# A change to a kernel

A Trainium2 kernel in raw Bass. Each change is traced through the code before it is run; then its result is given, and at the end why.

## The inputs

From the reference program:

~~~python
D_MODEL = 1024
BATCH = 1
SEQ = 512
DEPTH = 2
DEC_BATCH = 8
DEC_SEQ = 16
PAST_LEN = 256
CHUNK = 64
EPS = 1e-6
N_EVEN = (DEPTH + 1) // 2
N_ODD = DEPTH // 2
A_HEADS = 4
A_DK = 128
A_DV = 128
A_KW = A_HEADS * A_DK
A_VW = A_HEADS * A_DV
B_HEADS = 4
B_DK = 128
B_DV = 128
B_KW = B_HEADS * B_DK
B_VW = B_HEADS * B_DV
ROPE_BASE = 10000.0
IN0_WIDTH = 2 * A_KW + 2 * A_VW + 2 * B_KW + 2 * B_VW
MIX_WIDTH = A_VW + B_VW
C_HEADS = 4
C_INNER = 2 * D_MODEL
C_DH = C_INNER // C_HEADS
C_CONV = 4
C_BLOCK = 4
C_NBLK = C_INNER // C_BLOCK
D_FF = -(-8 * D_MODEL // (3 * 256)) * 256
kernel_name = 'hybrid_hgrn2_retnet_mlstm_stream_step'
_drawn_inputs = setup_inputs
def setup_inputs(seed: int = 0) -> dict:
    key = jax.random.key(seed)
    ks = iter(jax.random.split(key, 48))
    f32 = jnp.float32
    nrm = lambda shape, scale: scale * jax.random.normal(next(ks), shape, f32)
    gain = lambda shape: 1.0 + 0.05 * jax.random.normal(next(ks), shape, f32)
    return {
        'x_prompt': nrm((BATCH, SEQ, D_MODEL), 1.0),
        'x_sample': nrm((DEC_BATCH, DEC_SEQ, D_MODEL), 1.0),
        'state_hgrn': nrm((N_EVEN, DEC_BATCH, A_HEADS, A_DK, A_DV), 0.5),
        'state_ret': nrm((N_EVEN, DEC_BATCH, B_HEADS, B_DK, B_DV), 0.5),
        'state_mlstm_c': nrm((N_ODD, DEC_BATCH, C_HEADS, C_DH, C_DH), 0.1),
        'state_mlstm_n': nrm((N_ODD, DEC_BATCH, C_HEADS, C_DH), 0.1),
        'state_mlstm_m': nrm((N_ODD, DEC_BATCH, C_HEADS), 1.0),
        'state_conv': nrm((N_ODD, DEC_BATCH, C_CONV - 1, C_INNER), 1.0),
        'norm_mix': gain((DEPTH, D_MODEL)),
        'norm_ffn': gain((DEPTH, D_MODEL)),
        'norm_final': gain((D_MODEL,)),
        'w_in0': nrm((N_EVEN, D_MODEL, IN0_WIDTH), D_MODEL ** -0.5),
        'lb_logits': nrm((N_EVEN + 1, A_KW), 0.5),
        'hgrn_norm': gain((N_EVEN, A_DV)),
        'ret_norm': gain((N_EVEN, B_DV)),
        'w_out0': nrm((N_EVEN, MIX_WIDTH, D_MODEL), MIX_WIDTH ** -0.5),
        'w_up1': nrm((N_ODD, D_MODEL, 2 * C_INNER), D_MODEL ** -0.5),
        'conv_w': nrm((N_ODD, C_CONV, C_INNER), C_CONV ** -0.5),
        'conv_b': nrm((N_ODD, C_INNER), 0.02),
        'w_q1': nrm((N_ODD, C_NBLK, C_BLOCK, C_BLOCK), C_BLOCK ** -0.5),
        'w_k1': nrm((N_ODD, C_NBLK, C_BLOCK, C_BLOCK), C_BLOCK ** -0.5),
        'w_v1': nrm((N_ODD, C_NBLK, C_BLOCK, C_BLOCK), C_BLOCK ** -0.5),
        'w_ig': nrm((N_ODD, 3 * C_INNER, C_HEADS), (3 * C_INNER) ** -0.5),
        'b_ig': nrm((N_ODD, C_HEADS), 0.1),
        'w_fg': nrm((N_ODD, 3 * C_INNER, C_HEADS), (3 * C_INNER) ** -0.5),
        'b_fg': jnp.linspace(3.0, 6.0, C_HEADS, dtype=f32)[None, :] + nrm((N_ODD, C_HEADS), 0.1),
        'mlstm_norm': gain((N_ODD, C_DH)),
        'mlstm_skip': gain((N_ODD, C_INNER)),
        'w_down1': nrm((N_ODD, C_INNER, D_MODEL), C_INNER ** -0.5),
        'w_ffn_gate': nrm((DEPTH, D_MODEL, D_FF), D_MODEL ** -0.5),
        'w_ffn_up': nrm((DEPTH, D_MODEL, D_FF), D_MODEL ** -0.5),
        'w_ffn_down': nrm((DEPTH, D_FF, D_MODEL), D_FF ** -0.5),
    }
def setup_inputs(seed=0):
    import zlib
    import numpy as np
    out = dict(_drawn_inputs(seed))
    spreads = {}
    factors = {'mlstm_norm': 2.968, 'mlstm_skip': 4.634}
    for name, (base, spread) in spreads.items():
        noise = np.random.default_rng([zlib.crc32(name.encode()), seed]).standard_normal(out[name].shape)
        drawn = base * np.exp(spread * noise) if base else spread * noise
        out[name] = __import__('jax').numpy.asarray(drawn.astype(out[name].dtype))
    for name, factor in factors.items():
        out[name] = (out[name] * factor).astype(out[name].dtype)
    return out
~~~

## The kernel

This version passes the check below. Parts that the changes do not touch are left out, as marked.

~~~python
from contextlib import ExitStack
import concourse.bass as bass
from concourse import mybir
F32 = mybir.dt.float32
F32R = mybir.dt.float32r
U8 = mybir.dt.uint8
ACT = mybir.ActivationFunctionType
ALU = mybir.AluOpType
P = 128
D = 1024
SEQ, NB, TS = 512, 8, 16
NP = SEQ // P
T = SEQ + NB * TS
HT = T // 2
KD = D // P
H = 4
FF_PARTS = (16, 6)
CI = 16
KH = 4
DH = KH * P
NCONV = 4
GW = 32
XS = NCONV - 1 + TS
XW = NCONV - 1 + SEQ + NB * XS
# ... lines 25 to 31 left out
FF_UNITS = sum(2 * f + 8 * (2 if f > 8 else 1) for f in FF_PARTS)
U_FF0 = U_OUT0 + 8
U_UP1 = U_FF0 + FF_UNITS
U_DN1 = U_UP1 + 32
U_FF1 = U_DN1 + 16
N_UNITS = U_FF1 + FF_UNITS
PAR = {}
# ... lines 39 to 44 left out
CON = {}
# ... lines 46 to 51 left out
class Steps:
    def __init__(self, sem, names, base=0):
        self.sem, self.names, self.n, self.base = sem, {x: i + 1 for i, x in enumerate(names)}, len(names), base
    def at(self, name, r=0):
        return r * self.n + self.base + self.names[name]
    def rounds(self, r):
        return r * self.n + self.base
def trunk(nc, io):
    ctx = ExitStack()
    with ctx:
        sem = lambda name: ctx.enter_context(nc.semaphore(name))
        top = [16512]
        def sb(name, shape, dt=F32, at=None):
            n = mybir.dt.size(dt)
            for x in shape[1:]:
                n *= x
            n = (n + 31) // 32 * 32
            if at is None:
                off = top[0]
                top[0] += n
            else:
                off = at[0]
                at[0] += n
            assert top[0] <= 229312, (name, top[0])
            return nc.alloc_sbuf_tensor_at(name, shape, dt, offset=off)
        xT = sb("xT", [P, KD, T])
        at_h = top[0]
# ... lines 79 to 81 left out
        wraw = [sb(f"wraw{s}", [P, KD, P]) for s in range(2)]
        whi, wlo = zip(*[(sb(f"whi{s}", [P, KD, P], F32R), sb(f"wlo{s}", [P, KD, P], F32R)) for s in range(2)])
        at_a = top[0]
        ah = sb("ah", [P, CI, T], F32R)
        top[0] = at_a + CI * XW * 4
        al = sb("al", [P, CI, T], F32R)
# ... lines 88 to 127 left out
        psd = [ctx.enter_context(nc.psum_tensor(f"psd{s}", [P, 2, 512], F32)) for s in range(2)]
        psm = ctx.enter_context(nc.psum_tensor("psm", [P, 4, 512], F32))
        w_loaded = [sem(f"w_loaded{s}") for s in range(2)]
        w_taken = sem("w_taken")
        w_high = sem("w_high")
        w_split = sem("w_split")
        pe_unit = sem("pe_unit")
        evac = [sem(f"evac{s}") for s in range(2)]
# ... lines 136 to 145 left out
        def pe_dense(pe, n, g, hi, lo, k0=0, nk=8, first=True, last=True, ready=None, between=None,
                     ks=None, more=False, ready_high=None):
            ks = list(range(nk)) if ks is None else ks
            (nc_, ne), (gc, ge) = n, g
            slot, pair = nc_ % 2, gc % 2
            pe.wait_ge(w_split, nc_ + 2 * ne + 1)
            if first and not (isinstance(ge, int) and gc + 2 * ge < 2):
                pe.wait_ge(evac[pair], gc // 2 + ge)
            for k in ks:
                if ready_high is not None:
                    pe.wait_ge(*ready_high(k))
                elif ready is not None:
                    pe.wait_ge(*ready(k))
                x0, x1 = halves(hi, k0 + k)
                l0, l1 = halves(lo, k0 + k)
                wh, wl = whi[slot][:, k, :], wlo[slot][:, k, :]
                o0, o1 = psd[pair][:, 0, 0:HT], psd[pair][:, 1, 0:HT]
                st, en = first and k == ks[0], last and not more and k == ks[-1]
                pe.matmul(o0, wh, x0, start=st, stop=False)
                pe.matmul(o1, wh, x1, start=st, stop=False)
                if ready_high is not None:
                    pe.wait_ge(*ready(k))
                pe.matmul(o0, wh, l0, start=False, stop=False)
                pe.matmul(o1, wh, l1, start=False, stop=False)
                pe.matmul(o0, wl, x0, start=False, stop=en)
                mm = pe.matmul(o1, wl, x1, start=False, stop=en)
                if k == nk // 2 - 1 and between is not None:
                    between()
            if not more:
                mm.then_inc(pe_unit, 1)
        class Norm:
# ... lines 177 to 205 left out
            def begin(self, v):
                v.memset(nacc[:], 0.0).then_inc(self.acc_done, 1)
            def add(self, v, k, s):
                if isinstance(k, int) and k == KD - 1:
                    return
                v.wait_ge(self.sq_done, k + 1)
                v.wait_ge(self.acc_done, k + 1)
                v.tensor_tensor(nacc[:], nacc[:], sq[s][:], ALU.add).then_inc(self.acc_done, 1)
# ... lines 214 to 240 left out
            def ready(self, k):
                return self.lo_done[k % 2], k // 2 + 1
            def pe(self, p):
# ... lines 244 to 250 left out
                last = sq[(KD - 1) % 2]
# ... lines 252 to 261 left out
        G_DN1 = G_UP1 + 32
# ... lines 263 to 271 left out
        norm3 = Norm("n3", PAR["ffn"] + 8, G_N3, U_FF1, lambda k: left(G_DN1 + k))
# ... lines 273 to 390 left out
        def in0_unit(pe, h, j, between=None, **ready):
# ... lines 392 to 598 left out
        kept = sem("kept")
        x1, h1, r1 = [16512], [at_h], [at_m]
        xp = sb("xp", [P, CI, XW], at=[at_a])
        xc = sb("xc", [P, CI, T], at=[at_a + CI * XW * 4])
        qkp = sb("mqk", [P, 2, KH, T], at=h1)
        tv = sb("mtv", [P, 2, NP + 1, DH], at=h1)
        qT, kT, ktok, vtok = qkp[:, 0], qkp[:, 1], tv[:, 0], tv[:, 1]
# ... lines 606 to 623 left out
        cst = sb("cst", [P, CI, NB, NCONV - 1], at=r2)
        cpo = sb("cpo", [P, CI, NCONV - 1], at=r2)
        gt = sb("gt", [P, CI, 8], at=r2)
        gC = sb("gC", [P, CI, GW], at=r2)
        gX = sb("gX", [P, CI, GW], at=r2)
        gsel = sb("gsel", [P, GW], at=r2)
        wgx = sb("wgx", [P, 3, CI, 4, 8], at=r2)
        assert r2[0] <= 229312, r2[0]
# ... lines 632 to 634 left out
        assert x1[0] <= at_h
        r3, x3, q3 = [r1[0]], [16512], [at_w]
        Cp = sb("Cp", [P, KH, DH], at=r3)
        ztp = sb("ztp", [P, KH, SEQ], at=x3)
        blk = [sb(f"blk{s}", [P, 3, P], at=x3) for s in range(2)]
        zts = sb("zts", [P, KH, T - SEQ], at=x3)
        em = sb("em", [P, T], at=x3)
        rs = sb("rs", [P, T], at=x3)
        assert x3[0] <= at_h
        Cs = {x: sb(f"Cs{x}", [P, NB // 2, DH], at=q3) for x in "ABC"}
# ... lines 645 to 651 stand in the diff
        qz = sb("qz", [P, 2, KH, P], at=r3)
        rt = sb("rt", [P, KH, P], at=r3)
        sqs = sb("sqs", [P, KH, P], at=r3)
        xs = sb("xs", [P, KH, P], at=r3)
        assert r3[0] <= 229312, r3[0]
        flat = lambda p: p.rearrange("p a c -> p (a c)")
        pD = [flat(psd[s][:, :, :]) for s in range(2)]
        pM = [flat(psm[:, 2 * s:2 * s + 2, :]) for s in range(2)]
        B = [psd[0][:, 0, :], psd[0][:, 1, :], psd[1][:, 0, :], psd[1][:, 1, :]]
        U = [B[2], B[3], bank[2], bank[3]]
        off_at = lambda c: T + P * sum(NP - 1 - i for i in range(c))
        tiles5 = range(NP + 1)
# ... lines 664 to 669 stand in the diff
                self.pad = sem("m_pad")
                self.conv = sem("m_conv")
                self.xc = sem("m_xc")
                self.zsil = sem("m_zsil")
# ... lines 674 to 677 left out
                self.gS = Steps(sem("m_gS"), ["pre", "abs", "exp", "ln", "E", "W", "a"])
# ... lines 679 to 681 left out
                self.P = Steps(sem("m_P"), [(x, k) for k in kts for x in ("qk", "v", "tk")]
                               + ["rM", "rW", "rE", "sc", "off"] + [("num", f) for f in kts] + ["den"]
# ... lines 684 to 687 left out
                self.V = Steps(sem("m_V"), [(x, k) for k in kts for x in ("v", "x")]
# ... lines 689 to 691 left out
                               + [x for u in units for x in ({0: ["qn", "nsd"], 1: ["nP", "nS", "dmax", "dmaxS"],
                                  3: [("xc", k) for k in kts]}.get(u, [])
                                  + [("C", u, j) for j in kts])])
                self.S = Steps(sem("m_S"), [(x, k) for k in kts for x in ("k", "x", "q", "tk")]
                               + ["em", "exp"] + [("off", i) for i in range(NOFF)] + ["qz0", "qz1"]
                               + [("num", f) for f in kts] + ["dn", "dnS", "D", "DS", ("Cp", 0)]
                               + [("sq", k) for k in kts] + [("Cp", 1), ("Cp", 2), "lnv", "rs", ("Cp", 3), "rt"])
                self.G = Steps(sem("m_G"), [("h", k) for k in range(1, KH)] + [("s", k) for k in range(1, KH)] + ["sD"])
                self.PT = Steps(sem("m_PT"), ["tok", "sumS", "varS"])
                self.VT = Steps(sem("m_VT"), [("ln", k) for k in kts] + [("sk", 0), ("sk", 1), "xcS", ("sk", 2), ("sk", 3)]
                                + [("lnS", k) for k in kts] + [("skS", k) for k in kts])
                self.ST = Steps(sem("m_ST"), ["numS", "sqS", "lnvS", "rsS"] + [("hi", k) for k in kts] + ["hiS"])
                self.GT = Steps(sem("m_GT"), [("z", k) for k in kts] + [("lo", k) for k in kts] + ["zS", "loS"])
                self.B = sem("m_B")
                self.X = sem("m_X")
                self.qz0 = sem("m_qz0")
                self.cin = {x: sem(f"m_cin{x}") for x in "ABCDEF"}
# ... lines 709 to 720 stand in the diff
                dst = xp[:, bass.ds(2 * i + s, 1), :].rearrange("p a c -> p (a c)")
                src = psd[g % 2]
                a.activation(dst[:, NCONV - 1:NCONV - 1 + HT], src[:, 0, 0:HT], ACT.Copy)
                a.activation(dst[:, NCONV - 1 + HT:NCONV - 1 + SEQ], src[:, 1, 0:SEQ - HT], ACT.Copy)
                a.activation(streams(dst, NCONV - 1, TS), src[:, 1, SEQ - HT:HT].rearrange("p (b c) -> p b c", c=TS),
                             ACT.Copy).then_inc(evac[g % 2], 1)
            def silu_x(self, a, ft, s):
                a.wait_ge(self.conv, 4 * ft + 4)
                a.activation(xc[:, bass.ds(ft, 1), :].rearrange("p a c -> p (a c)"), cv[s][:], ACT.Silu)\
                    .then_inc(self.xc, 1)
            def conv_tile(self, v, ft, s, later):
                g = G_UP1 + s
                if later:
                    v.wait_ge(self.xc, ft - 1)
                v.wait_ge(evac[g % 2], g // 2 + (ft - s) // 2 + 1 if isinstance(ft, int) else g // 2 + self.i + 1)
                src = xp[:, bass.ds(ft, 1), :].rearrange("p a c -> p (a c)")
                out = (cv[s][:, 0:SEQ], cv[s][:, SEQ:T].rearrange("p (b c) -> p b c", c=TS))
                for tap in range(NCONV):
                    w = par[:, bass.ds(PAR["convw"] + CI * tap + ft, 1)]
                    part = (src[:, tap:tap + SEQ], streams(src, tap, TS))
                    if tap:
                        v.wait_ge(self.conv, 4 * ft + tap)
                    for n in range(2):
# ... lines 744 to 746 left out
                        else:
                            ins = v.scalar_tensor_tensor(out[n], part[n], w, out[n], ALU.mult, ALU.add)
                    ins.then_inc(self.conv, 1)
            def act(self, a):
                a.wait_ge(norm2.v_done, KD)
                a.dma_start(io["x_kept"], xT[:]).then_inc(kept, 16)
# ... lines 753 to 756 left out
                a.dma_start(cst[:], io["conv"]).then_inc(self.w_in, 16)
                a.dma_start(wqkv[:], io["wqkv"]).then_inc(self.w_in, 16)
                a.dma_start(wgx[:], io["wgx"]).then_inc(self.w_in, 16)
                a.dma_start(gsm[:], io["gsm"]).then_inc(self.w_in, 16)
                a.dma_start(nS[:], io["st_n"]).then_inc(self.w_in, 16)
                for s in range(2):
                    self.evac_x(a, 0, s)
                    if s:
                        self.silu_x(a, 0, 0)
                with a.Fori(1, CI // 2) as i:
# ... lines 767 to 773 stand in the diff
                    if not (isinstance(i, int) and i == 0):
                        a.wait_ge(self.zst[s], 16 * i)
                    a.activation(two(zb[s][:]), psd[g % 2][:, :, 0:HT], ACT.Silu).then_inc(evac[g % 2], 1)
                    a.wait_ge(evac[g % 2], g // 2 + i + 1)
                    a.dma_start(io["z_kept"][bass.ds(2 * i + s, 1)].rearrange("a p c -> p (a c)"), zb[s][:])\
# ... lines 779 to 784 stand in the diff
                P_, V_, S_ = self.gP, self.gV, self.gS
                ln_exp_set(a)
                a.wait_ge(P_.sem, P_.at("gate"))
                a.activation(pre[:], pM[0][:, 0:T], ACT.Copy).then_inc(S_.sem, 1)
# ... lines 789 to 822 left out
            def fold(self, v):
# ... lines 824 to 837 left out
                for dst, xs in ((gC, (0, 1)), (gX, (2,))):
                    for x in xs:
                        for o in range(4):
                            w = wqkv[:, x, :, o:o + 1].broadcast_to([P, CI, 8])
                            first = x == xs[0] and o == 0
# ... lines 843 to 845 left out
            def vec(self, v):
# ... lines 847 to 861 left out
                first = lambda r: st(r)[:, :, 0:1]
# ... lines 863 to 952 left out
                    pe.wait_ge(V_.sem, V_.at(("C", NB - 1, KH - 1), h - 1))
# ... lines 954 to 980 left out
                pe.wait_ge(self.V.sem, self.V.at(("C", NB - 1, KH - 1), h))
# ... lines 982 to 989 left out
            def pe_tail_var(self, pe, h):
                pe.wait_ge(self.ST.sem, self.ST.at("sqS", h))
                for k in range(KH):
                    pe.matmul(bank[2][:, P:2 * P], ones, sqs[:, k, :], start=(k == 0), stop=False)
                pe.matmul(bank[2][:, P:2 * P], ones, att[:, SEQ:T], start=False, stop=True).then_inc(self.PT.sem, 1)
# ... lines 995 to 1013 left out
                    pe.wait_ge(*((V_.sem, V_.at(("C", u - 1, j), h)) if u else (S_.sem, S_.at(("num", j), h))))
                    pe.matmul(U[j], ktok[32 * j:32 * (j + 1), NP, tt(k)], vm[par_][32 * j:32 * (j + 1), :], start=True,
                              stop=True).then_inc(P_.sem, 1)
            def pe_head(self, pe, h):
# ... lines 1018 to 1043 left out
                off = (bank[0][:, 0:3 * P], bank[1][:, 0:2 * P], bank[0][:, 3 * P:4 * P])
# ... lines 1045 to 1057 left out
                pe.wait_ge(S_.sem, S_.at(("off", NOFF - 1), h))
                part = [att[:, off_at(c):off_at(c + 1)] for c in range(NP - 1)]
# ... lines 1060 to 1068 left out
                pe.wait_ge(S_.sem, S_.at("qz1", h))
# ... lines 1070 to 1080 left out
                        pe.wait_ge(V_.sem, V_.at(("xc", KH - 1), h))
# ... lines 1082 to 1088 left out
                pe.wait_ge(V_.sem, V_.at("qn", h))
# ... lines 1090 to 1105 left out
                    pe.wait_ge(S_.sem, S_.at(("Cp", k - 2), h))
# ... lines 1107 to 1119 left out
            def vec_head(self, v, h):
# ... lines 1121 to 1167 left out
                if h:
                    self.vec_skip_s(v, h - 1)
                for u in range(NB):
                    self.vec_beside(v, h, u)
# ... lines 1172 to 1178 stand in the diff
                ns = nS[:, h, :, :]
                if u == 0:
                    v.tensor_tensor(rt[:].rearrange("p k (b c) -> p k b c", c=TS),
                                    qT[:, :, SEQ:T].rearrange("p k (b c) -> p k b c", c=TS),
                                    ns.unsqueeze(3).broadcast_to([P, KH, NB, TS]), ALU.mult).then_inc(V_.sem, 1)
                    v.wait_ge(V_.sem, V_.at("qn", h))
                    v.tensor_tensor(ns, ns, dec[:, NP:NP + NB].unsqueeze(1).broadcast_to([P, KH, NB]), ALU.mult)\
                        .then_inc(V_.sem, 1)
                elif u == 1:
# ... lines 1188 to 1190 left out
                    v.tensor_tensor(ns, ns, bank[0][:, 2 * P:2 * P + KH * NB].rearrange("p (k b) -> p k b", b=NB), ALU.add)\
                        .then_inc(V_.sem, 1)
                    for c0, c1 in ((0, SEQ), (SEQ, T)):
                        v.scalar_tensor_tensor(att[:, c0:c1], em[:, c0:c1], LARGE, att[:, c0:c1], ALU.min, ALU.max)\
# ... lines 1195 to 1206 left out
            def vec_skip(self, v, h, ks):
                for k in ks:
                    ft = KH * h + k
                    v.wait_ge(self.VT.sem, self.VT.at(("ln", k), h))
                    v.scalar_tensor_tensor(xc[:, ft, 0:SEQ], xc[:, ft, 0:SEQ], par[:, PAR["skip"] + ft:PAR["skip"] + ft + 1],
                                           hb[:, ft, 0:SEQ], ALU.mult, ALU.add).then_inc(self.VT.sem, 1)
            def vec_center_s(self, v, h):
                hs = hb[:, KH * h:KH * (h + 1), SEQ:T]
                v.wait_ge(self.PT.sem, self.PT.at("sumS", h))
                v.scalar_tensor_tensor(hs, bank[2][:, 0:P].unsqueeze(1).broadcast_to([P, KH, P]), -1.0 / DH, hs, ALU.mult,
                                       ALU.add).then_inc(self.VT.sem, 1)
            def vec_skip_s(self, v, h):
                v.wait_ge(self.ST.sem, self.ST.at("rsS", h))
                for k in range(KH):
                    hk = hb[:, KH * h + k, SEQ:T]
                    v.scalar_tensor_tensor(hk, hk, par[:, PAR["mnorm"] + k:PAR["mnorm"] + k + 1], rs[:, SEQ:T], ALU.mult,
                                           ALU.mult).then_inc(self.VT.sem, 1)
                for k in range(KH):
                    ft = KH * h + k
                    v.wait_ge(self.VT.sem, self.VT.at(("lnS", k), h))
                    v.scalar_tensor_tensor(xc[:, ft, SEQ:T], xc[:, ft, SEQ:T], par[:, PAR["skip"] + ft:PAR["skip"] + ft + 1],
                                           hb[:, ft, SEQ:T], ALU.mult, ALU.add).then_inc(self.VT.sem, 1)
            def vec_tail(self, v, h):
                self.vec_ln(v, h)
# ... lines 1231 to 1237 stand in the diff
                    .then_inc(self.X, 1)
            def act_head(self, a, h):
                P_, V_, S_ = self.P, self.V, self.S
                for k in range(KH):
                    a.wait_ge(P_.sem, P_.at(("qk", k), h))
                    if h and k == 0:
                        a.wait_ge(self.cst["F"], 16 * h)
                    a.activation(kT[:, k, 0:SEQ], B[1], ACT.Copy).then_inc(S_.sem, 1)
                    a.activation(qkp[:, :, k, SEQ:T], bank[0][:, 0:2 * P].rearrange("p (a c) -> p a c", c=P), ACT.Copy)\
                        .then_inc(S_.sem, 1)
                    a.activation(qT[:, k, 0:SEQ], B[0], ACT.Copy).then_inc(S_.sem, 1)
# ... lines 1249 to 1253 left out
                    a.activation(ktok[:, 0:NP, tt(k)], B[3].rearrange("p (t c) -> p t c", c=P), ACT.Copy)\
# ... lines 1255 to 1263 left out
                a.wait_ge(P_.sem, P_.at("off", h))
# ... lines 1265 to 1298 left out
                    a.wait_ge(V_.sem, V_.at(("xc", k), h))
# ... lines 1300 to 1309 left out
                a.wait_ge(P_.sem, P_.at("R", h))
                a.activation(rt[:].rearrange("p k c -> p (k c)"), B[1], ACT.Copy).then_inc(S_.sem, 1)
            def act_num_s(self, a, h):
                a.wait_ge(self.PT.sem, self.PT.at("tok", h))
                a.activation(hb[:, KH * h:KH * (h + 1), SEQ:T], bank[1].rearrange("p (k c) -> p k c", c=P), ACT.Copy)\
                    .then_inc(self.ST.sem, 1)
            def act_sq_s(self, a, h):
                a.wait_ge(self.VT.sem, self.VT.at("xcS", h))
                a.activation(sqs[:], hb[:, KH * h:KH * (h + 1), SEQ:T], ACT.Square).then_inc(self.ST.sem, 1)
            def act_rs_s(self, a, h):
                a.wait_ge(self.PT.sem, self.PT.at("varS", h))
                a.activation(rs[:, SEQ:T], bank[2][:, P:2 * P], ACT.Ln, bias=tiny[:], scale=1.0 / DH)\
                    .then_inc(self.ST.sem, 1)
                a.wait_ge(self.ST.sem, self.ST.at("lnvS", h))
                a.activation(rs[:, SEQ:T], rs[:, SEQ:T], ACT.Exp, scale=-0.5).then_inc(self.ST.sem, 1)
            def act_hi(self, a, h):
                for k in range(KH):
                    a.wait_ge(self.GT.sem, self.GT.at(("z", k), h))
                    a.activation(ah[:, KH * h + k, 0:SEQ], xc[:, KH * h + k, 0:SEQ], ACT.Copy).then_inc(self.ST.sem, 1)
            def act_hi_s(self, a, h):
                a.wait_ge(self.GT.sem, self.GT.at("zS", h))
                a.activation(ah[:, KH * h:KH * (h + 1), SEQ:T], xc[:, KH * h:KH * (h + 1), SEQ:T], ACT.Copy)\
                    .then_inc(self.ST.sem, 1)
# ... lines 1333 to 1341 stand in the diff
                    pool.wait_ge(self.gV.sem, self.gV.n)
                    self.blocks(pool, 0, 0)
                    self.blocks(pool, 0, 1)
                self.blocks(pool, h, 2)
# ... lines 1346 to 1354 left out
                if h:
                    self.pool_sample(pool, h - 1)
                one = kT[:, 0, 0:SEQ]
                for k in range(1, KH):
# ... lines 1359 to 1361 left out
                    pool.tensor_tensor(one, hb[:, KH * h, 0:SEQ] if k == 1 else one, hb[:, KH * h + k, 0:SEQ], ALU.add)\
                        .then_inc(G_.sem, 1)
                for k in range(1, KH):
                    pool.wait_ge(S_.sem, S_.at(("sq", k), h))
                    if k > 1:
                        pool.wait_ge(G_.sem, G_.at(("s", k - 1), h))
                    pool.tensor_tensor(one, one, kT[:, k, 0:SEQ], ALU.add).then_inc(G_.sem, 1)
                pool.wait_ge(G_.sem, G_.at(("s", KH - 1), h))
# ... lines 1370 to 1380 stand in the diff
                    pool.wait_ge(self.ST.sem, self.ST.at(("hi", k), h))
                    pool.tensor_tensor(al[:, ft, 0:SEQ], xc[:, ft, 0:SEQ], ah[:, ft, 0:SEQ].bitcast(F32), ALU.subtract)\
                        .then_inc(self.GT.sem, 1)
            def pool_sample(self, pool, h):
                part = lambda x: x[:, KH * h:KH * (h + 1), SEQ:T]
                pool.wait_ge(self.VT.sem, self.VT.at(("skS", KH - 1), h))
                pool.tensor_tensor(part(xc), part(xc), zts[:], ALU.mult).then_inc(self.GT.sem, 1)
                pool.wait_ge(self.ST.sem, self.ST.at("hiS", h))
                pool.tensor_tensor(part(al), part(xc), part(ah).bitcast(F32), ALU.subtract).then_inc(self.GT.sem, 1)
            def sp(self, sp):
                P_, V_, S_ = self.P, self.V, self.S
                sp.wait_ge(self.gS.sem, self.gS.n)
                sp.wait_ge(self.gV.sem, self.gV.n)
                def part(x, h, u):
                    o, k = self.unit(u)
                    return x[NB * h:NB * (h + 1)].rearrange("(j o) p k c -> o k p j c", o=2)[o, k]
                def load(h, u):
                    s, n = self.home(h, u)
                    if n:
                        sp.wait_ge(self.cst[s], 16 * n)
                    sp.dma_start(Cs[s][:], part(io["st_c"], h, u)).then_inc(self.cin[s], 16)
                def store(h, u):
# ... lines 1403 to 1408 stand in the diff
                    load(0, u)
                sp.wait_ge(self.outs, 48)
# ... lines 1411 to 1464 stand in the diff
                norm.begin(v)
            def tile(i, s):
                v.wait_ge(pe_unit, units[0] + units[1] * (2 * i + s + 1))
                x = xT[:, bass.ds(2 * i + s, 1), :].rearrange("p a (c d) -> p (a c) d", c=2)
                v.tensor_tensor(x, x, psd[(g0 + s) % 2][:, :, 0:HT], ALU.add).then_inc(evac[(g0 + s) % 2], 1)
                if norm is not None:
                    norm.add(v, 2 * i + s, s)
            with v.Fori(0, KD // 2 - 1) as i:
                for s in range(2):
                    tile(i, s)
            for s in range(2):
                tile(KD // 2 - 1, s)
        def pe_down(pe, u0, g0, nu, nk, ready, ready_at):
            for j in range(2):
                for q in range(nu):
                    pe_dense(pe, (u0 + nu * j + q, 0), (g0 + j, 0), ah, al, k0=q * KD, nk=nk, first=q == 0,
                             last=q == nu - 1,
                             ready=(lambda k: (ready, ready_at + q * KD + k)) if j == 0 and ready is not None else None)
            with pe.Fori(1, KD // 2) as i:
                for j in range(2):
                    for q in range(nu):
                        pe_dense(pe, (u0 + nu * j + q, nu * i), (g0 + j, i), ah, al, k0=q * KD, nk=nk, first=q == 0,
                                 last=q == nu - 1)
        class FeedForward:
# ... lines 1489 to 1524 left out
            def pe(self, pe):
                for f, before, u, g, nu in self.parts():
                    for j in range(4):
                        pe_dense(pe, (u + j, 0), (g + j, 0), xh, xl,
                                 ready=self.norm.ready if before == 0 and j == 0 else None,
# ... lines 1530 to 1538 left out
        def _(sp):
            def x_part(n):
                sp.dma_start(xT[:, 2 * n:2 * n + 2, :], io["x"][:, 2 * n:2 * n + 2, :]).then_inc(x_in[n], 16)
            x_part(0)
            first = CON["ident"]
            sp.dma_start(con[:, 0:first], io["con"][:, 0:first]).then_inc(con_in, 16)
            sp.dma_start(par[:], io["par"]).then_inc(con_in, 16)
            for n in range(1, KD // 2):
                x_part(n)
            for s in range(2):
                sp.dma_start(wraw[s][:], io["w"][s]).then_inc(w_loaded[s], 16)
            sp.dma_start(con[:, first:], io["con"][:, first:]).then_inc(con_all, 16)
            def stream(u0, u1):
                with sp.Fori(u0 // 2, u1 // 2) as i:
                    for s in range(2):
                        sp.wait_ge(w_split, 2 * i + s - 1)
                        sp.dma_start(wraw[s][:], io["w"][bass.ds(2 * i + s, 1)].rearrange("a p k c -> p (a k) c"))\
                            .then_inc(w_loaded[s], 16)
# ... lines 1557 to 1563 stand in the diff
            for s in range(2):
                sp.wait_ge(y_stored[s], 16 * KD // 2)
        @block.gpsimd
        def _(pool):
            def split(n, s, i, later):
                pool.wait_ge(w_loaded[s], 16 * i + 16)
                if later:
                    pool.wait_ge(pe_unit, n - 1)
                pool.sem_inc(w_taken, 1)
                pool.tensor_copy(whi[s][:], wraw[s][:]).then_inc(w_high, 1)
                pool.wait_ge(w_high, n + 1)
                pool.tensor_tensor(wlo[s][:], wraw[s][:], whi[s][:].bitcast(F32), ALU.subtract).then_inc(w_split, 1)
            for s in range(2):
                split(s, s, 0, False)
            def splits(u0, u1):
                with pool.Fori(u0 // 2, u1 // 2) as i:
                    for s in range(2):
                        split(2 * i + s, s, i, True)
            norm0.pool(pool)
            splits(2, U_FF0 + 2)
            norm1.pool(pool)
            splits(U_FF0 + 2, U_UP1 + 2)
            norm2.pool(pool)
# ... lines 1587 to 1598 stand in the diff
        @block.scalar
        def _(a):
            def load_head(h):
                if not (isinstance(h, int) and h == 0):
                    a.wait_ge(a_out, 16 * (2 * h))
                    a.wait_ge(b_out, 16 * (2 * h))
                a.dma_start(asmp[:], io["st_hgrn"][bass.ds(h, 1)].rearrange("a p b v -> p (a b) v")).then_inc(a_in, 16)
                a.dma_start(bsmp[:], io["st_ret"][bass.ds(h, 1)].rearrange("a p b v -> p (a b) v")).then_inc(b_in, 16)
                a.dma_start(dret[:], io["dret"][bass.ds(h, 1)].rearrange("a p b v -> p (a b) v")).then_inc(b_in, 16)
                a.dma_start(win[:], io["win"][bass.ds(h, 1)].rearrange("a p b v -> p (a b) v")).then_inc(b_in, 16)
            def store_a(h):
                a.wait_ge(aV.sem, aV.at("Sa1", h))
                a.dma_start(io["hgrn_p"][bass.ds(h, 1)].rearrange("a p v -> p (a v)"), ast[:]).then_inc(a_out, 16)
                a.dma_start(io["hgrn_s"][bass.ds(h, 1)].rearrange("a p b v -> p (a b) v"), asmp[:]).then_inc(a_out, 16)
            def store_b(h):
                a.wait_ge(bV.sem, bV.at("Sa1", h))
                a.dma_start(io["ret_p"][bass.ds(h, 1)].rearrange("a p v -> p (a v)"), bst[:]).then_inc(b_out, 16)
                a.dma_start(io["ret_s"][bass.ds(h, 1)].rearrange("a p b v -> p (a b) v"), bsmp[:]).then_inc(b_out, 16)
# ... lines 1617 to 1683 left out
        def _(v):
# ... lines 1685 to 1723 left out
            def low(n0, n1):
                for n in range(n0, n1):
                    k = MIX_ORDER[n]
                    v.wait_ge(mh, n + 1)
                    v.tensor_tensor(xl[:, k, :], mix[:, k, :], xh[:, k, :].bitcast(F32), ALU.subtract).then_inc(ml, 1)
# ... lines 1729 to 1735 left out
            b_vec_mix(v, H - 1)
            low(7, 8)
            vec_residual(v, (U_OUT0, 1), G_OUT0, norm1)
            norm1.vec(v)
# ... lines 1740 to 1747 stand in the diff
        @block.tensor
        def _(pe):
            pe.wait_ge(con_in, 16 * 2)
            norm0.pe(pe)
            def head(h, prev):
# ... lines 1753 to 1763 left out
                else:
                    in0_unit(pe, h, 0, ready=norm0.ready, ready_high=norm0.ready_high)
# ... lines 1766 to 1786 left out
            def out0(j, ks, first=False, more=True):
                pe_dense(pe, (U_OUT0 + j, 0), (G_OUT0 + j, 0), xh, xl, ready=lambda k: (ml, MIX_ORDER.index(k) + 1),
                         ks=ks, first=first, more=more)
# ... lines 1790 to 1807 left out
            for j in range(2):
                out0(j, [7], more=False)
            with pe.Fori(1, 4) as i:
                for s in range(2):
                    pe_dense(pe, (U_OUT0 + s, i), (G_OUT0 + s, i), xh, xl)
            norm1.pe(pe)
            ffn0.pe(pe)
            norm2.pe(pe)
            mlstm.pe(pe)
            mlstm.pe_tail_tok(pe, H - 1)
# ... lines 1818 to 1828 stand in the diff
                for j in range(2):
                    for q in range(2):
                        pe_dense(pe, (U_DN1 + 2 * j + q, 2 * i), (G_DN1 + j, i), ah, al, k0=q * KD, first=q == 0,
                                 last=q == 1)
            norm3.pe(pe)
# ... lines 1834 to 1883 left out
def _arrays(a):
# ... lines 1885 to 1899 left out
        out, at = [], 0
# ... lines 1901 to 1924 left out
    more = {"wgx": wgx, "wqkv": wqkv, "gsm": gsm, "st_n": st_n, "st_c": st_c, "conv": conv}
    return more | {"x": x.T.reshape(KD, P, T).transpose(1, 0, 2), "w": w, "par": par,
            "st_hgrn": a["state_hgrn"][0].transpose(1, 2, 0, 3), "st_ret": a["state_ret"][0].transpose(1, 2, 0, 3)}
_OUT = {"yT": (P, KD, T), "hgrn_p": (H, P, P), "hgrn_s": (H, P, NB, P), "ret_p": (H, P, P), "ret_s": (H, P, NB, P),
        "c_p": (H, P, KH, DH), "c_s": (H * NB, P, KH, DH), "n_p": (P, H, KH), "n_s": (P, H, KH, NB),
        "m_out": (H, 1 + NB), "conv_p": (P, CI, NCONV - 1), "conv_s": (P, CI, NB, NCONV - 1)}
_KEPT = {"x_kept": (P, KD, T), "z_kept": (CI, P, T)}
def kernel(**inputs):
# ... lines 1933 to 1938 left out
    io = {n: nc.dram_tensor(n, x.shape, F32, kind="ExternalInput").ap() for n, x in arrays.items()}
    io |= {n: nc.dram_tensor(n, s, F32, kind="ExternalOutput").ap() for n, s in _OUT.items()}
    io |= {n: nc.dram_tensor(n, s, F32, kind="Internal").ap() for n, s in _KEPT.items()}
# ... lines 1942 to 1954 left out
~~~

## The check

Each version is built for the chip and then run in the instruction-level simulator with its race detector on. The run must end, and the outputs must be finite and agree with the reference within bounds. A version can fail by a data race, a semaphore race, a deadlock, NaN or inf, wrong values, a read of memory that it has not written, or a refusal by the build. The simulator fills memory that was never written with NaN and refuses most reads of bytes that still belong to an earlier tile.

## Change 1, to the kernel above

~~~diff
--- before.py
+++ after.py
@@ -645,7 +645,11 @@
         assert q3[0] <= at_w + 6 * KD * P * 4
         Cs["D"], Cs["E"] = Cp, ztp
         Cs["F"] = sb("CsF", [P, NB // 2, DH], at=[at_h])
-        HOME = "DEABCFAB"
+        HOME = ["DEABCFAB"] * (H - 1) + ["DECABFEC"]
+        USES = "".join(HOME)
+        qz3 = [at_h + KH * P * 4 * 4]
+        ztl = [sb("ztl0", [P, SEQ], at=qz3)] + [kT[:, k, 0:SEQ] for k in range(1, KH)]
+        assert qz3[0] <= at_h + KH * T * 4
         NOFF = NP * (NP - 1) // 2
         att = sb("att", [P, T + NOFF * P], at=r3)
         vm = [sb(f"vm{s}", [P, DH], at=r3) for s in range(2)]
@@ -664,6 +668,7 @@
         def streams(ap, c0, w):
             return ap[:, NCONV - 1 + SEQ:XW].rearrange("p (b c) -> p b c", c=XS)[:, :, c0:c0 + w]
         Z_FIRST = 10
+        XE = 3
         class MLstm:
             def __init__(self):
                 self.w_in = sem("m_w_in")
@@ -709,12 +714,12 @@
                 self.cst = {x: sem(f"m_cst{x}") for x in "ABCDEF"}
                 self.zin = sem("m_zin")
                 self.cpst = sem("m_cpst")
-                self.w_free = sem("m_w_free")
+                self.ZL = sem("m_ZL")
             def unit(self, u):
                 return u // KH, u % KH
             def home(self, h, u):
-                x = HOME[u]
-                return x, HOME.count(x) * h + HOME[:u].count(x)
+                x = HOME[h][u]
+                return x, USES[:NB * h + u].count(x)
             def evac_x(self, a, i, s):
                 g = G_UP1 + s
                 a.wait_ge(pe_unit, U_UP1 + 2 * i + s + 1)
@@ -767,7 +772,6 @@
                     for s in range(2):
                         self.evac_x(a, i, s)
                         self.silu_x(a, 2 * i + s - 1, (s + 1) % 2)
-                self.silu_x(a, CI - 1, 1)
                 def gate_tile(i, s):
                     g = G_UP1 + CI + s
                     a.wait_ge(pe_unit, U_UP1 + CI + 2 * i + s + 1)
@@ -779,6 +783,7 @@
                         .then_inc(self.zst[s], 16)
                 for s in range(2):
                     gate_tile(0, s)
+                self.silu_x(a, CI - 1, 1)
                 with a.Fori(1, Z_FIRST // 2) as i:
                     for s in range(2):
                         gate_tile(i, s)
@@ -1172,7 +1177,7 @@
                     o, k = self.unit(u)
                     for j in range(KH):
                         v.wait_ge(P_.sem, P_.at(("su", u, j), h))
-                        C, b = Cs[HOME[u]][:, j, :], NP + 2 * j + o
+                        C, b = Cs[HOME[h][u]][:, j, :], NP + 2 * j + o
                         v.scalar_tensor_tensor(C, C, dec[:, b:b + 1], U[j], ALU.mult, ALU.add).then_inc(V_.sem, 1)
             def vec_beside(self, v, h, u):
                 P_, V_, S_ = self.P, self.V, self.S
@@ -1231,7 +1236,16 @@
                 self.vec_skip(v, h, (0, 1))
                 self.vec_center_s(v, h)
                 self.vec_skip(v, h, (2, 3))
+                v.wait_ge(w_high, U_DN1 + 2)
+                v.wait_ge(w_split, U_DN1 + 1)
+                v.tensor_tensor(wlo[1][:], wraw[1][:], whi[1][:].bitcast(F32), ALU.subtract).then_inc(w_split, 1)
                 self.vec_skip_s(v, h)
+                part = lambda x: x[:, KH * h:KH * (h + 1), SEQ:T]
+                v.wait_ge(self.VT.sem, self.VT.at(("skS", KH - 1), h))
+                v.wait_ge(self.zin, 32 * h + 16 * (KH + 1))
+                v.tensor_tensor(part(xc), part(xc), zts[:], ALU.mult).then_inc(self.ZL, 1)
+                v.wait_ge(self.ST.sem, self.ST.at("hiS", h))
+                v.tensor_tensor(part(al), part(xc), part(ah).bitcast(F32), ALU.subtract).then_inc(self.ZL, 1)
             def act_streams(self, a, h):
                 x = xp[:, KH * h:KH * (h + 1), NCONV - 1 + SEQ:XW].rearrange("p k (b c) -> p k b c", c=XS)
                 a.activation(xs[:].rearrange("p k (b c) -> p k b c", c=TS), x[:, :, :, NCONV - 1:XS], ACT.Copy)\
@@ -1333,9 +1347,15 @@
             def act_tail(self, a, h):
                 self.act_num_s(a, h)
                 self.act_sq_s(a, h)
+                a.wait_ge(self.cst["C"], 16 * USES.count("C"))
+                a.wait_ge(w_loaded[1], 16 * (U_DN1 // 2) + 16)
+                a.wait_ge(w_high, U_DN1 + 1)
+                a.activation(whi[1][:], wraw[1][:], ACT.Copy).then_inc(w_high, 1)
                 self.act_rs_s(a, h)
                 self.act_hi(a, h)
-                self.act_hi_s(a, h)
+                a.wait_ge(self.ZL, 1)
+                a.activation(ah[:, KH * h:KH * (h + 1), SEQ:T], xc[:, KH * h:KH * (h + 1), SEQ:T], ACT.Copy)\
+                    .then_inc(self.ST.sem, 1)
             def pool_head(self, pool, h):
                 S_, G_ = self.S, self.G
                 if h == 0:
@@ -1370,11 +1390,11 @@
                 pool.wait_ge(S_.sem, S_.at("D", h))
                 pool.tensor_tensor(one, one, att[:, 0:SEQ], ALU.add).then_inc(G_.sem, 1)
             def pool_z(self, pool, h, ks):
-                pool.wait_ge(self.zin, 32 * (h + 1))
+                pool.wait_ge(self.zin, 32 * (h + 1) if h < H - 1 else 32 * h + 16 * (KH + 1))
                 for k in ks:
                     x = xc[:, KH * h + k, 0:SEQ]
                     pool.wait_ge(self.VT.sem, self.VT.at(("sk", k), h))
-                    pool.tensor_tensor(x, x, ztp[:, k, :], ALU.mult).then_inc(self.GT.sem, 1)
+                    pool.tensor_tensor(x, x, ztp[:, k, :] if h < H - 1 else ztl[k][:], ALU.mult).then_inc(self.GT.sem, 1)
             def pool_lo(self, pool, h):
                 for k in range(KH):
                     ft = KH * h + k
@@ -1403,6 +1423,13 @@
                     s, n = self.home(h, u)
                     sp.wait_ge(V_.sem, V_.at(("C", u, KH - 1), h))
                     sp.dma_start(part(io["c_s"], h, u), Cs[s][:]).then_inc(self.cst[s], 16)
+                def z_load(z, c0, c1, h):
+                    sp.dma_start(z, io["z_kept"][KH * h:KH * (h + 1), :, c0:c1].rearrange("k p c -> p k c"))\
+                        .then_inc(self.zin, 16)
+                def c_load(h):
+                    sp.wait_ge(S_.sem, S_.at(("Cp", KH - 1), h))
+                    sp.dma_start(io["c_p"][h:h + 1].rearrange("a p k c -> p (a k) c"), Cp[:]).then_inc(self.cpst, 16)
+                at_home = lambda h, x: HOME[h].index(x)
                 sp.wait_ge(w_split, U_DN1)
                 sp.wait_ge(pe_unit, U_DN1)
                 for u in (1, 2, 3, 4):
@@ -1411,54 +1438,76 @@
                 for s in range(2):
                     sp.wait_ge(self.zst[s], 16 * CI // 2)
                 load(0, 0)
-                for h in range(H):
-                    more = h < H - 1
+                for h in range(H - 1):
                     sp.wait_ge(P_.sem, P_.at("off", h))
                     sp.wait_ge(S_.sem, S_.at("qz1", h))
                     sp.wait_ge(V_.sem, V_.at("qn", h))
                     load(h, 5)
                     for u in range(3):
                         store(h, u)
-                    sp.wait_ge(self.cst["E"], 16 * (h + 1))
-                    sp.dma_start(ztp[:], io["z_kept"][KH * h:KH * (h + 1), :, 0:SEQ].rearrange("k p c -> p k c"))\
-                        .then_inc(self.zin, 16)
                     load(h, 6)
                     store(h, 3)
                     load(h, 7)
+                    sp.wait_ge(self.cst["E"], 16 * (h + 1))
+                    z_load(ztp[:], 0, SEQ, h)
                     store(h, 4)
                     if h:
                         sp.wait_ge(self.GT.sem, self.GT.at("zS", h - 1))
-                    sp.dma_start(zts[:], io["z_kept"][KH * h:KH * (h + 1), :, SEQ:T].rearrange("k p c -> p k c"))\
-                        .then_inc(self.zin, 16)
+                    z_load(zts[:], SEQ, T, h)
                     store(h, 5)
-                    if more:
-                        load(h + 1, 4)
+                    load(h + 1, at_home(h + 1, "C"))
                     store(h, 6)
                     store(h, 7)
-                    if more:
-                        load(h + 1, 2)
-                    sp.wait_ge(S_.sem, S_.at(("Cp", KH - 1), h))
-                    sp.dma_start(io["c_p"][h:h + 1].rearrange("a p k c -> p (a k) c"), Cp[:]).then_inc(self.cpst, 16)
-                    if more:
-                        load(h + 1, 3)
-                        sp.wait_ge(self.cpst, 16 * (h + 1))
-                        load(h + 1, 0)
-                        sp.wait_ge(self.GT.sem, self.GT.at(("z", KH - 1), h))
-                        load(h + 1, 1)
-                for s in "CAB":
-                    sp.wait_ge(self.cst[s], 16 * HOME.count(s) * H)
-                    if s == "A":
-                        for u in range(2):
-                            sp.dma_start(wraw[u][:], io["w"][U_DN1 + u]).then_inc(w_loaded[u], 16)
-                    if s == "B":
-                        sp.sem_inc(self.w_free, 1)
-                for s in "DEF":
-                    sp.wait_ge(self.cst[s], 16 * HOME.count(s) * H)
-                sp.wait_ge(self.zin, 32 * H)
+                    load(h + 1, at_home(h + 1, "A"))
+                    c_load(h)
+                    load(h + 1, at_home(h + 1, "B"))
+                    sp.wait_ge(self.cpst, 16 * (h + 1))
+                    load(h + 1, 0)
+                    sp.wait_ge(self.GT.sem, self.GT.at(("z", KH - 1), h))
+                    load(h + 1, 1)
+                self.sp_last(sp, load, store, z_load, c_load)
+            def sp_last(self, sp, load, store, z_load, c_load):
+                h = H - 1
+                P_, V_, S_ = self.P, self.V, self.S
+                stored = lambda x: sp.wait_ge(self.cst[x], 16 * USES.count(x))
+                def weights(n):
+                    sp.dma_start(wraw[n % 2][:], io["w"][n]).then_inc(w_loaded[n % 2], 16)
+                sp.wait_ge(P_.sem, P_.at("off", h))
+                sp.wait_ge(S_.sem, S_.at("qz1", h))
+                sp.wait_ge(V_.sem, V_.at("qn", h))
+                load(h, 5)
+                store(h, 0)
+                store(h, 1)
+                store(h, 2)
+                load(h, 6)
+                store(h, 3)
+                load(h, 7)
+                store(h, 4)
+                stored("A")
+                weights(U_DN1)
+                weights(U_DN1 + 1)
+                sp.wait_ge(self.GT.sem, self.GT.at("zS", h - 1))
+                z_load(zts[:], SEQ, T, h)
+                store(h, 5)
+                sp.wait_ge(self.G.sem, self.G.at(("s", KH - 1), h))
+                for k in range(KH):
+                    sp.dma_start(ztl[k][:], io["z_kept"][KH * h + k, :, 0:SEQ]).then_inc(self.zin, 16)
+                store(h, 6)
+                store(h, 7)
+                stored("E")
+                sp.dma_start(xT[:, 0:XE, :], io["x_kept"][:, 0:XE, :]).then_inc(kept, 16)
+                c_load(h)
+                for u in range(2):
+                    sp.wait_ge(w_split, U_DN1 + 1 + u)
+                    weights(U_DN1 + 2 + u)
+                for s in "DFABC":
+                    stored(s)
+                sp.wait_ge(self.zin, 32 * (H - 1) + 16 * (KH + 1))
                 sp.wait_ge(self.cpst, 16 * H)
-                sp.wait_ge(self.GT.sem, self.GT.rounds(H))
-                sp.wait_ge(self.PT.sem, self.PT.at("varS", H - 1))
-                sp.dma_start(xT[:], io["x_kept"]).then_inc(kept, 16)
+                sp.wait_ge(self.ZL, 2)
+                sp.wait_ge(self.GT.sem, self.GT.at(("lo", KH - 1), h))
+                sp.wait_ge(self.PT.sem, self.PT.at("varS", h))
+                sp.dma_start(xT[:, XE:KD, :], io["x_kept"][:, XE:KD, :]).then_inc(kept, 16)
         mlstm = MLstm()
         def vec_residual(v, units, g0, norm=None):
             if norm is not None:
@@ -1557,7 +1606,7 @@
             stream(2, U_FF0 + FF_UNITS)
             stream(U_UP1, U_DN1)
             mlstm.sp(sp)
-            stream(U_DN1 + 2, N_UNITS)
+            stream(U_DN1 + 4, N_UNITS)
             for k in range(KD):
                 sp.wait_ge(normf.v_done, k + 1)
                 sp.dma_start(io["yT"][:, k, :], ntmp[k % 2][:]).then_inc(y_stored[k % 2], 16)
@@ -1587,12 +1636,11 @@
             splits(U_UP1 + 2, U_DN1)
             for h in range(H):
                 mlstm.pool_head(pool, h)
+            pool.wait_ge(mlstm.cst["B"], 16 * USES.count("B"))
+            split(U_DN1, 0, U_DN1 // 2, True)
             mlstm.pool_z(pool, H - 1, range(KH))
-            pool.wait_ge(mlstm.w_free, 1)
-            split(U_DN1, 0, U_DN1 // 2, True)
             mlstm.pool_lo(pool, H - 1)
-            split(U_DN1 + 1, 1, U_DN1 // 2, True)
-            mlstm.pool_sample(pool, H - 1)
+            pool.wait_ge(w_split, U_DN1 + 2)
             splits(U_DN1 + 2, U_FF1 + 2)
             norm3.pool(pool)
             splits(U_FF1 + 2, N_UNITS)
@@ -1740,8 +1788,14 @@
             ffn0.vec(v)
             norm2.vec(v)
             mlstm.vec(v)
-            v.wait_ge(kept, 32)
-            vec_residual(v, (U_DN1, 2), G_DN1, norm3)
+            v.wait_ge(mlstm.cpst, 16 * H)
+            norm3.begin(v)
+            for k in range(KD):
+                v.wait_ge(pe_unit, U_DN1 + 2 * (k + 1))
+                v.wait_ge(kept, 32 if k < XE else 48)
+                x = xT[:, k, :].rearrange("p (c d) -> p c d", c=2)
+                v.tensor_tensor(x, x, psd[(G_DN1 + k) % 2][:, :, 0:HT], ALU.add).then_inc(evac[(G_DN1 + k) % 2], 1)
+                norm3.add(v, k, k % 2)
             norm3.vec(v)
             ffn1.vec(v)
             normf.vec(v)
@@ -1818,11 +1872,14 @@
             mlstm.pe_tail_sum(pe, H - 1)
             pe.wait_ge(mlstm.GT.sem, mlstm.GT.rounds(H - 1))
             pe.wait_ge(mlstm.ST.sem, mlstm.ST.rounds(H - 1))
-            pe_dense(pe, (U_DN1, 0), (G_DN1, 0), ah, al, last=False, between=lambda: mlstm.pe_tail_var(pe, H - 1))
+            pe_dense(pe, (U_DN1, 0), (G_DN1, 0), ah, al, last=False, more=True, ks=range(2))
+            mlstm.pe_tail_var(pe, H - 1)
+            pe_dense(pe, (U_DN1, 0), (G_DN1, 0), ah, al, first=False, last=False, ks=range(2, KD))
             pe_dense(pe, (U_DN1 + 1, 0), (G_DN1, 0), ah, al, k0=KD, first=False, more=True, ks=range(KD // 2))
             pe.wait_ge(mlstm.ST.sem, mlstm.ST.rounds(H))
+            pe.wait_ge(mlstm.GT.sem, mlstm.GT.at(("lo", KH - 1), H - 1))
             pe_dense(pe, (U_DN1 + 1, 0), (G_DN1, 0), ah, al, k0=KD, first=False, ks=range(KD // 2, KD),
-                     ready=lambda k: (mlstm.GT.sem, mlstm.GT.rounds(H)))
+                     ready=lambda k: (mlstm.ZL, 2))
             for q in range(2):
                 pe_dense(pe, (U_DN1 + 2 + q, 0), (G_DN1 + 1, 0), ah, al, k0=q * KD, first=q == 0, last=q == 1)
             with pe.Fori(1, KD // 2) as i:
~~~

### Trace

1. The diff, hunk by hunk.
- HOME becomes one string per head; `USES` is their join. `ztl0` and `kT[:,1..3]` become z buffers.
- `XE = 3`; semaphore `w_free` goes and `ZL` comes; `home` counts in `USES`.
- `silu_x(CI-1)` moves behind two gate tiles.
- `Cs[HOME[h][u]]` in the state update.
- vec tail: writes `wlo[1]`, increments `w_split`, does the sample z product and `al`, increments `ZL`.
- act tail: writes `whi[1]`, increments `w_high`; the sample high part waits on `ZL`.
- `pool_z` reads `ztl` in the last head.
- SP: reordered loads, new `sp_last`, xT restored by two DMAs on `kept`, weights U_DN1..U_DN1+3 issued there, stream from U_DN1+4.
- Pool: split U_DN1 before `pool_z`, no split of U_DN1+1, no last `pool_sample`.
- Vector: residual unrolled, `kept` waited at 32 for k<3 and at 48 after that.
- PE: unit U_DN1 cut around `pe_tail_var`; last half waits on `lo` and `ZL`.

2. Slots. Each Cs is 4*512*4 = 8192 B, each wraw/whi/wlo 4096 B. With q3 starting at at_w, A covers wraw0/1, B whi0/wlo0, C whi1/wlo1. USES is DEABCFAB three times, then DECABFEC: A 7, B 7, C 5, D 4, E 5, F 4. In head 3, `load(h,6)` goes to E with n = 3+1 = 4, so it waits for the store of u=1; `load(h,7)` goes to C with n = 4, the store of u=2. The cross-head loads use `at_home(3,"C")`=2, A=3, B=4, then 0 and 1. With 5, 6 and 7 every unit is loaded once.

3. Do the weights land on live states? `stored("A")` waits for 112, after `store(h,3)`, the last use of A. Pool waits for cst B at 112 before split U_DN1, and Act for cst C at 80 before `whi[1]`. Each covers exactly the bytes it frees.

4. Counts of the shared split. Pool makes w_high U_DN1+1 and w_split U_DN1+1. Act waits for w_high U_DN1+1 and makes it U_DN1+2; Vector waits for that and for w_split U_DN1+1, then makes w_split U_DN1+2; Pool waits for that value before U_DN1+2. SP sends U_DN1+2 after w_split U_DN1+1 and U_DN1+3 after U_DN1+2, and the stream at U_DN1+4 waits for U_DN1+3. No wraw slot is overwritten early. `w_taken` gets one increment fewer, since Pool no longer splits U_DN1+1; no printed line waits on it, and any waiter is in omitted lines.

5. ztl bytes. qT is 4*640*4 = 10240 B. `ztl0` is bytes 8192..10240 of it, beyond CsF's 0..8191, and the assert holds with equality. qT's head-3 use ends under the off, qz1 and qn waits that precede `load(h,5)`. kT[1..3] held squares, and SP waits for G ("s",3), the last sum that reads them. All four DMAs and the zts DMA are waited for together: 96 + 80 = 176 in both Pool and Vector. A total over the group leaves nothing to mix.

6. Cycles in the tail? Act needs Pool's first split, which needs `store(h,4)`; Pool's head needs only earlier Act steps. Vector needs `whi[1]` from Act, which needs cst C, hence `store(h,7)`; SP reaches it after zS of head 2 and G "s", both made in Pool's head 3. Vector then raises ZL to 1, Act writes the high part, Vector makes ZL 2. PE's first call takes k=0,1 with `more=True` and no increment, the second k=2..7 with one, so pe_unit counts stay whole. `pe_tail_var` needs only sqS, which Act gives before its new waits. No cycle appears.

7. xT in two parts. Part one is 3*640*4 = 7680 B, inside ztp's 8192 B, and follows `stored("E")` at 80. Part two covers blk, zts, em and rs, and waits for ZL 2, the last `lo` and varS. ZL 2 also follows the `rs` reads of `vec_skip_s`. The memory under both parts is free when each is issued.

8. Can the count on `kept` tell the parts apart? Act's x_kept store gives 16. SP then issues `xT[:, 0:XE, :] ... .then_inc(kept, 16)` and later `xT[:, XE:KD, :] ... .then_inc(kept, 16)`. Vector does `v.wait_ge(kept, 32 if k < XE else 48)`. The sense of 32 is "part one has landed". That needs either part two to be issued after part one is complete, or after Vector has passed 32.

9. SP's waits between the two DMAs: Act's ("Cp", KH - 1) in `c_load`, w_split U_DN1+1 and U_DN1+2, cst D, F, A, B, C, zin 176, cpst 64, ZL 2, GT lo, PT varS. None is on `kept`. cpst reports another DMA, issued after part one, and the Trainium skill's DMA page on bandwidth and descriptors says completion is not FIFO even per issuing engine. So part two can be in flight while part one is unfinished.

10. Does Vector pass 32 before part two is issued? Vector first waits for `pe_unit, U_DN1 + 2`, whose last half waits for ZL 2 and `lo`. SP issues part two on the same ZL 2 and `lo`. No edge leads from Vector's wait to SP's second DMA. Sixteen per-engine increments of each DMA count on one semaphore: for example 16 + 10 from part one + 6 from part two = 32, with rows of xT[0:3] not yet landed. The same skill page names this case, two DMAs in flight sharing one semaphore, and asks for a semaphore per slot. At 48 the wait is a total and is sound.

11. Does a usual long gap help? Part one may well land early, since several µs of work follow it, so the values would probably be right. That is timing, not order: the wait at 32 can be met by increments of either DMA. Contrast `x_in[n]`, separate per part, and `w_loaded[s]`, gated by w_split.

12. Remaining places. `norm3.begin` now follows cpst 64 and the Vector tail; nacc's address is in omitted lines. The moved `silu_x(CI-1)` still waits for conv 4*15+4, which of Act's work needs only what is already issued: the x evacuations, the earlier `silu_x` and the `w_in` loads. PE's k=4..7 of unit U_DN1+1 waits for hi rounds, `lo` and ZL 2, covering all of head 3.

13. Weighing: slots, weights, z buffers and the wait graph close. The wait for 32 on `kept` is open on every schedule as far as ordering goes, although values probably stay right. The forecast is that the race detector stops on a semaphore race at `kept`; a data race on xT[0:3] is the same hole seen second.

Verdict before the run: it fails with a semaphore race (chance of passing: 12 in 100).

### Result

The version passed the check. It also gave the right result on a Trainium2 chip.

## Why change 1 passed

A near version failed with a data race:

~~~text
RaceCondition: Single-core race (core 0)
WRITE(wraw0_52) without proper synchronization with prior op READ(wraw0_52) which is Pool instruction #414, but this WRITE is only synchronized with Pool instructions through #413. The current op is SDMA packets on HWDGE queue of SP (qSPDynamicHW) engines 0,1,2,3,4,5,6,7,8,9,10,11,12,13,14,15 (#232 on engine 0).
Prior Instruction I-858 :  PL TensorCopy out=[dt.float32r@whi0_54_set:[[1024, 128], [1, 1024]]] in=[dt.float32@wraw0_52_set:[[1024, 128], [1, 1024]]]  update:S[w_high]++1
[cut]
~~~

From that version to this one:

~~~diff
--- before.py
+++ after.py
@@ -1607,5 +1607,5 @@
             stream(U_UP1, U_DN1)
             mlstm.sp(sp)
-            stream(U_DN1 + 2, N_UNITS)
+            stream(U_DN1 + 4, N_UNITS)
             for k in range(KD):
                 sp.wait_ge(normf.v_done, k + 1)
~~~

The place most open to doubt is the pair of `kept` loads. SP issues `xT[:, 0:XE, :]` and then `c_load(h)` on the same queue. It waits `sp.wait_ge(self.cpst, 16 * H)` before `xT[:, XE:KD, :]`. Both earlier DMAs have 128 partitions outermost, so by the Trainium skill's DMA page each uses all 16 engines. That page also states that a semaphore increment lands only after every earlier write from its engine. All 16 increments of `c_load` therefore imply that part one's data and increments have landed. `cpst` at 64 is a full total, so 32 on `kept` is reached before part two is issued. Vector's own `v.wait_ge(mlstm.cpst, 16 * H)` gives it the same fact.

The near version shows a different line at work. `sp_last` already loads U_DN1+2 and U_DN1+3. `stream(U_DN1 + 2, N_UNITS)` loads U_DN1+2 into `wraw0` again, behind a wait for `w_split` U_DN1+1 that `sp_last` has already met. Pool's `tensor_copy` for U_DN1+2 may still be reading: the message names that read, #414, and a write ordered only through #413 (likely the last subtract of `pool_lo`, which SP awaits through `GT` before it leaves `sp_last`). With `stream(U_DN1 + 4, N_UNITS)` the first load waits for U_DN1+3, which comes after that unit's split.

The trace in hindsight. Step 9 went wrong. It dismissed `cpst` because it "reports another DMA" and completion is not FIFO. The page's counterexample is a later k = 1 DMA against an earlier k = 16 one. The trace never worked out k for `xT[:, 0:XE, :]` or `c_load(h)`. Both move 128 partitions, so k = 16 on the same ring, and the strongly ordered increments close the gap. Step 10's mix of 16 + 10 + 6 cannot occur, because part two is not issued until part one's 16 increments have landed. Step 11's appeal to timing and step 13's verdict fall with it. Step 12 met Vector's `cpst` wait but tied it only to `norm3.begin`. Step 4 had the stream count right, the point on which the near version fails, but did not name it as the riskiest line.

To carry over. When two DMAs share a semaphore, work out k for each and for any fully awaited DMA issued between them on the same queue. If that DMA and the earlier one both use all 16 engines, its complete count also proves the earlier one landed.
